# A change to a kernel

A Trainium2 kernel in raw Bass for eight cores. Each change is traced through the code before it is run; then its result is given, and at the end why.

## The inputs

From the reference program:

~~~python
D_MODEL = 1024
BATCH = 1
SEQ = 2048
DEPTH = 1
MIX_WIDTH = D_MODEL
HGRN_WIDTH = D_MODEL // 2
HGRN_EXPAND = 128
HGRN_HEADS = HGRN_WIDTH // HGRN_EXPAND
HGRN_DV = HGRN_WIDTH // HGRN_HEADS
HGRN_CHUNK = 64
FOX_WIDTH = MIX_WIDTH - HGRN_WIDTH
FOX_HEAD_DIM = 64
FOX_HEADS = FOX_WIDTH // FOX_HEAD_DIM
Q_BLOCK = 128
D_FF = 4 * D_MODEL
NORM_EPS = 1e-6
SPLIT_SIZES = (HGRN_WIDTH, HGRN_WIDTH, HGRN_WIDTH, HGRN_WIDTH,
               FOX_WIDTH, FOX_WIDTH, FOX_WIDTH, FOX_HEADS)
IN_COLS = sum(SPLIT_SIZES)
SPLIT_POINTS = tuple(int(v) for v in np.cumsum(SPLIT_SIZES)[:-1])
kernel_name = "hymba_hgrn2_fox_hybrid"
_drawn_inputs = setup_inputs
def setup_inputs(seed: int = 0) -> dict:
    key = jax.random.key(seed)
    ks = jax.random.split(key, 12)
    f32 = jnp.float32
    x = jax.random.normal(ks[0], (BATCH, SEQ, D_MODEL), f32)
    lower_bounds = 0.1 * jax.random.normal(ks[1], (DEPTH, HGRN_WIDTH), f32)
    norm1_w = 1.0 + 0.02 * jax.random.normal(ks[2], (DEPTH, D_MODEL), f32)
    w_in = jax.random.normal(ks[3], (DEPTH, D_MODEL, IN_COLS), f32) * D_MODEL ** -0.5
    fox_f_bias = jax.random.uniform(ks[4], (DEPTH, FOX_HEADS), f32, minval=0.0, maxval=3.0)
    q_norm_w = 1.0 + 0.02 * jax.random.normal(ks[5], (DEPTH, FOX_HEAD_DIM), f32)
    k_norm_w = 1.0 + 0.02 * jax.random.normal(ks[6], (DEPTH, FOX_HEAD_DIM), f32)
    hgrn_norm_w = 1.0 + 0.02 * jax.random.normal(ks[7], (DEPTH, HGRN_DV), f32)
    w_out = jax.random.normal(ks[8], (DEPTH, MIX_WIDTH, D_MODEL), f32) * MIX_WIDTH ** -0.5
    norm2_w = 1.0 + 0.02 * jax.random.normal(ks[9], (DEPTH, D_MODEL), f32)
    w_up = jax.random.normal(ks[10], (DEPTH, D_MODEL, D_FF), f32) * D_MODEL ** -0.5
    w_down = jax.random.normal(ks[11], (DEPTH, D_FF, D_MODEL), f32) * D_FF ** -0.5
    return {"x": x, "lower_bounds": lower_bounds, "norm1_w": norm1_w, "w_in": w_in,
            "fox_f_bias": fox_f_bias, "q_norm_w": q_norm_w, "k_norm_w": k_norm_w,
            "hgrn_norm_w": hgrn_norm_w, "w_out": w_out, "norm2_w": norm2_w,
            "w_up": w_up, "w_down": w_down}
def setup_inputs(seed=0):
    import zlib
    import numpy as np
    out = dict(_drawn_inputs(seed))
    spreads = {}
    factors = {'q_norm_w': 8.0, 'k_norm_w': 8.0, 'hgrn_norm_w': 6.681, 'norm2_w': 3.372}
    for name, (base, spread) in spreads.items():
        noise = np.random.default_rng([zlib.crc32(name.encode()), seed]).standard_normal(out[name].shape)
        drawn = base * np.exp(spread * noise) if base else spread * noise
        out[name] = __import__('jax').numpy.asarray(drawn.astype(out[name].dtype))
    for name, factor in factors.items():
        out[name] = (out[name] * factor).astype(out[name].dtype)
    return out
~~~

## The kernel

This version passes the check below. Parts that the changes do not touch are left out, as marked.

~~~python
from contextlib import ExitStack
import concourse.bass as bass
from concourse import mybir
F32 = mybir.dt.float32
F32R = mybir.dt.float32r
ALU = mybir.AluOpType
ACT = mybir.ActivationFunctionType
AX = mybir.AxisListType
CORES = 8
P = 128
BANK = 512
S = 2048
DM = 1024
DT = DM // P
TT = S // P
OWN = TT // CORES
EARLIER = TT - OWN
HH = 4
FH = 8
FD = 64
# ... lines 21 to 25 left out
LV = 7
# ... lines 27 to 31 left out
FC = DFF // BANK
# ... lines 33 to 45 left out
SLOT = [g % 2 if g <= HF else (g + 1) % 2 if g <= OUT1 else (2, 1, 0)[(g - UP[0]) % 3] for g in range(GROUPS)]
BEFORE = [max((b for b in range(g) if SLOT[b] == SLOT[g]), default=None) for g in range(GROUPS)]
LAST = TT - 2
JOBS = [(g, n) for g in (HQ, HG, FQ, HF0, FK, FV) for n in range(OWN)] + [(g, n) for n in range(OWN, LAST) for g in (FK, FV)]
JOBS += [(g, n) for g in (FK, FV) for n in range(LAST, TT)] + [(HI, n) for n in range(OWN)]
# ... lines 51 to 55 left out
VALUE_COLS = slice(0, BANK // 2), slice(BANK // 2, BANK + FH)
VALUE_BANKS = [(5, 6) if n in (1, TT - 1) else (1, 2) for n in range(TT)]
def accumulators(g, n):
    if g == FV:
        return VALUE_BANKS[n]
    return (FIRST_BANK[g] + n if n < OWN else 7 if n == TT - 1 else 0,)
# ... lines 62 to 67 stand in the diff
PIECES = len(ROWS)
BOTH = PARTS
ROW_AT = [0, S - (BETWEEN + 1) * P]
SMALL = {"lb": BANK, "qk_w": 2 * FD, "hgrn_w": P, "f_bias": FH, "ff": DT * FH, "pad": FH * TT}
SMALL_AT = {name: sum(list(SMALL.values())[:i]) for i, name in enumerate(SMALL)}
def three_pass(nc, out, l_hi, l_lo, r_hi, r_lo, first, last):
    nc.tensor.matmul(out, l_hi, r_hi, start=first, stop=False)
    nc.tensor.matmul(out, l_hi, r_lo, start=False, stop=False)
    return nc.tensor.matmul(out, l_lo, r_hi, start=False, stop=last)
def bcast(row, n):
    return bass.AP(tensor=row.tensor, offset=row.offset, ap=[[0, P], [1, n]])
class Arena:
    def __init__(self, nc, base):
        self.nc, self.next, self.places, self.next_late = nc, (base + 31) // 32 * 32, {}, LATE
    def late(self, name, shape, dt=F32):
        assert self.next_late == LATE or self.next <= LATE
        size = 4
        for n in shape[1:]:
            size *= n
        at, self.next_late = self.next_late, self.next_late + size
        return self.nc.alloc_sbuf_tensor_at(name, shape, dt, offset=at)
# ... lines 89 to 97 left out
class Shared:
    def __init__(self, nc, ctx):
        def sb(name, shape, dt=F32):
            return ctx.enter_context(nc.sbuf_tensor(name, shape, dt))
        def sem(name):
            return ctx.enter_context(nc.semaphore(name))
        self.ident, self.ident_r = sb("ident", [P, P]), sb("ident_r", [P, P], F32R)
        self.later, self.later_r = sb("later", [P, P]), sb("later_r", [P, P], F32R)
        self.ones = sb("ones", [P, P])
        self.carry_r = sb("carry_r", [P, P], F32R)
        self.beyond, self.beyond_r = sb("beyond", [P, P]), sb("beyond_r", [P, P], F32R)
        self.neg_half = sb("neg_half", [P, FH])
        self.eps_fd, self.eps_p, self.eps_dm = (sb(n, [P, cols]) for n, cols in (("eps_fd", FH), ("eps_p", HH), ("eps_dm", 1)))
        self.small, self.one_less = sb("small", [P, sum(SMALL.values())]), sb("one_less", [P, BANK])
        self.lb, self.hgrn_w, self.f_bias = (self.packed(n) for n in ("lb", "hgrn_w", "f_bias"))
        self.qk_w = self.packed("qk_w").rearrange("p (two e) -> p two e", two=2)
        self.ff = self.packed("ff").rearrange("p (d h) -> p d h", d=DT)
        self.pad = self.packed("pad")
        self.w1 = sb("w1", [P, DT])
        raw = sb("raw", [P, PAIRS, 2, BANK])
        self.raw = [raw[:, k] for k in range(PAIRS)]
        self.w_hi = [sb(f"w_hi{k}", [P, DT, cols], F32R) for k, cols in enumerate((BANK, BANK + FH))]
        self.w_lo = [sb(f"w_lo{k}", [P, DT, cols], F32R) for k, cols in enumerate((BANK, BANK + FH))]
        self.rstd = sb("rstd", [P, TT])
        self.g_own, self.v_own, self.fox = (sb(n, [P, OWN, BANK]) for n in ("g_own", "v_own", "fox"))
        self.within, self.q_decayed = sb("within", [P, HH, OWN, P]), sb("q_decayed", [P, HH, OWN * P])
        self.kv, self.decay = sb("kv", [P, HH, P]), sb("decay", [P, HH])
        self.s0, self.s1 = sb("s0", [P, HH, P]), sb("s1", [P, HH, P])
        self.banks = ctx.enter_context(nc.psum_tensor("banks", [P, 8, BANK], F32))
        self.w1_in, self.w1_ready = sem("w1_in"), sem("w1_ready")
        self.first_w_in, self.first_w_hi = sem("first_w_in"), sem("first_w_hi")
        self.raw_in = [sem(f"raw_in{k}") for k in range(SLOTS)]
        (self.w_hi_done, self.w_lo_done, self.acc_ready, self.f_ready, self.i_ready, self.o_ready, self.up_ready,
         self.down_ready, self.small_in, self.pool_made, self.dve_made, self.cum_stored, self.acc_free) = (sem(n) for n in (
             "w_hi_done", "w_lo_done", "acc_ready", "f_ready", "i_ready", "o_ready", "up_ready", "down_ready",
             "small_in", "pool_made", "dve_made", "cum_stored", "acc_free"))
        self.turn_stored, self.v_stored = ([sem(f"{n}_stored{k}") for k in range(2)] for n in ("turn", "v"))
# ... lines 135 to 159 left out
        use = RAW_USES[slot].index((g, k))
# ... lines 161 to 185 left out
def cut_lo(nc, dve, c, g, pairs=range(PAIRS)):
    for k in pairs:
# ... lines 188 to 193 left out
        for j in range(2):
            d = 2 * k + j
            m = nc.vector.scalar_tensor_tensor(c.w_lo[SLOT[g]][:, d, 0:BANK], raw[:, j], c.w1[:, d:d + 1],
                                               c.w_hi[SLOT[g]][:, d, 0:BANK].bitcast(F32), ALU.mult, ALU.subtract)
        m.then_inc(c.w_lo_done, 1)
class Tiles:
    def __init__(self, nc, ctx, arena, x, x_own):
        def sem(name):
            return ctx.enter_context(nc.semaphore("x_" + name))
        self.nc, self.x, self.x_own = nc, x, x_own
        self.raw = arena.put("x_raw", [P, 2, DT, P])
        self.raw_own = arena.put("x_raw_own", [P, PAIRS, OWN, 2, P], over="x_raw")
        self.hi, self.lo = arena.put("x_hi", [P, 2, DT, P], F32R), arena.put("x_lo", [P, 2, DT, P], F32R)
        self.first_in, self.x_in = ([sem(f"{n}{k}") for k in range(count)] for n, count in (("first_in", PAIRS), ("in", 2)))
        self.hi_done, self.lo_done = (sem(n) for n in ("hi_done", "lo_done"))
# ... lines 209 to 238 left out
    def product(self, pe, c, out, g, m, first_use, ds=range(DT)):
        for d in ds:
# ... lines 241 to 243 left out
            if not first_use:
                last = three_pass(self.nc, out, x_hi, x_lo, w_hi, w_lo, d == 0, d == DT - 1)
# ... lines 246 to 252 left out
            if d % 2 == 1:
                c.wait_lo(pe, g, d // 2)
                for e in (d - 1, d):
                    last = self.nc.tensor.matmul(out, self.hi[:, m % 2, e, :], c.w_lo[SLOT[g]][:, e, 0:BANK], start=False,
                                                 stop=e == DT - 1)
        return last
    def product_halves(self, pe, c, outs, g, m, first_use, ds=range(DT)):
        for d in ds:
            self.wait_cut(pe, m, d, ds)
            if first_use and d % 2 == 0:
                c.wait_hi(pe, g, d // 2)
                c.wait_lo(pe, g, d // 2)
            for out, cols in zip(outs, VALUE_COLS):
                last = three_pass(self.nc, out, self.hi[:, m % 2, d, :], self.lo[:, m % 2, d, :], c.w_hi[SLOT[g]][:, d, cols],
                                  c.w_lo[SLOT[g]][:, d, cols], d == 0, d == DT - 1)
        return last
# ... lines 269 to 280 stand in the diff
        self.q_tok, self.f_tok = (arena.put("r_" + n, [P, OWN, BANK], over="r_e", skip=skip)
                                  for n, skip in (("q_tok", 0), ("f_tok", 4 * OWN * BANK)))
# ... lines 283 to 289 stand in the diff
             "mask_step", "blank", "kept", "turned", "turn_out", "lnf_done", "b_done", "eb_done", "d_done", "e_done", "ql_done",
             "k_done", "kl_done", "decay_done", "a_ready", "masked_done", "a_done", "kdt_ready", "kdt_done", "kv_ready", "kv_done"))
# ... lines 292 to 297 stand in the diff
        self.c.wait_lo(pool, RINGED, PAIRS - 1)
        self.nc.gpsimd.memset(self.ql[:], 0.0).then_inc(self.blank, 1)
        self.nc.gpsimd.memset(self.kl[:], 0.0).then_inc(self.blank, 1)
        pool.wait_ge(self.blank, 2)
    def masks(self, pool):
# ... lines 303 to 309 stand in the diff
                                    channel_multiplier=1).then_inc(self.mask_step, 1)
            step += 1
            pool.wait_ge(self.mask_step, step)
# ... lines 313 to 319 stand in the diff
        pool.wait_ge(self.kept, 1)
        nc.gpsimd.memset(self.keep[:].rearrange("p (n w) -> p n w", w=P)[:, :, 0:1], 0.0).then_inc(self.kept, 1)
    def turn_tokens(self, pe, j):
        src = (self.q_tok, self.f_tok)[j // OWN][:, j % OWN]
        pe.wait_ge(self.turn_out, j)
        for h in range(HH):
            m = self.nc.tensor.transpose(self.small_ps[:, h * P:(h + 1) * P], src[:, h * P:(h + 1) * P], self.c.ident[:])
        m.then_inc(self.turned, 1)
    def copy_turned(self, act, j):
        act.wait_ge(self.turned, j + 1)
        dst = (self.q, self.f)[j // OWN][:, :, OWN - 1 - j % OWN, :]
        self.nc.scalar.copy(dst, self.small_ps[:].rearrange("p (h t) -> p h t", h=HH)).then_inc(self.turn_out, 1)
    def act_logs(self, act, h):
        act.wait_ge(self.turn_out, 2 * OWN)
        act.wait_ge(self.b_done, h)
        self.nc.scalar.activation(self.lnf[:], self.flat(self.f, h), ACT.Ln).then_inc(self.lnf_done, 1)
    def act_exponents(self, act, h, levels):
        for lvl in levels:
            act.wait_ge(self.d_done, 8 * h + lvl + 1)
            if lvl < LV:
                ev = self.halves(self.e[:, lvl, :], lvl)
                self.nc.scalar.activation(ev[:, :, 1, :], ev[:, :, 1, :], ACT.Exp)
                self.nc.scalar.activation(ev[:, :, 0, :], ev[:, :, 0, :], ACT.Exp, scale=-1.0).then_inc(self.e_done, 1)
            else:
                self.nc.scalar.activation(self.e[:, LV, :], self.e[:, LV, :], ACT.Exp, scale=-1.0).then_inc(self.e_done, 1)
# ... lines 345 to 349 left out
    def act_key(self, act, h):
        act.wait_ge(self.kdt_ready, h + 1)
        self.nc.scalar.copy(self.kdt[:, h, :], self.small_ps[:, 0:P]).then_inc(self.kdt_done, 1)
    def dve_sums(self, dve, h):
        dve.wait_ge(self.lnf_done, h + 1)
        dve.wait_ge(self.eb_done, h)
        if h == 0:
            dve.wait_ge(self.kept, 2)
        self.nc.vector.tensor_tensor_scan(self.b[:], self.keep[:], self.lnf[:], 0.0, ALU.mult, ALU.add).then_inc(self.b_done, 1)
# ... lines 359 to 364 stand in the diff
        for lvl in levels:
            w2 = 128 >> lvl if lvl < LV else P
            bv = self.b[:].rearrange("p (n w) -> p n w", w=w2)
            at = w2 // 2 - 1 if lvl < LV else P - 1
            self.nc.vector.tensor_tensor(self.e[:, lvl, :].rearrange("p (n w) -> p n w", w=w2), bv,
                                         bv[:, :, at:at + 1].broadcast_to([P, self.WIDTH // w2, w2]), ALU.subtract).then_inc(self.d_done, 1)
    def dve_queries(self, dve, h, levels):
        if h == 0 and levels[0] == 0:
            dve.wait_ge(self.blank, 2)
# ... lines 374 to 380 stand in the diff
                dst, src, by = self.c.q_decayed[:, h, :], self.flat(self.q, h), self.eb[:]
# ... lines 382 to 396 stand in the diff
    def pool_keys(self, pool, h, levels):
        pool.wait_ge(self.k_done, h + 1)
        for lvl in levels:
            pool.wait_ge(self.e_done, 8 * h + lvl + 1)
            if lvl < LV:
                pool.wait_ge(self.a_ready, OWN * h)
                dst, src, by = (self.halves(ap, lvl)[:, :, 0, :] for ap in (self.kl[:, lvl, :], self.k[:], self.e[:, lvl, :]))
            else:
                pool.wait_ge(self.kdt_ready, h)
                dst, src, by = self.kd[:], self.k[:], self.e[:, LV, :]
            self.nc.gpsimd.tensor_tensor(dst, src, by, ALU.mult).then_inc(self.kl_done, 1)
    def pe_levels(self, pe, h, chunk):
        n, t = OWN * h + chunk, slice(chunk * P, (chunk + 1) * P)
        pe.wait_ge(self.ql_done, 8 * h + 8)
# ... lines 411 to 418 stand in the diff
    def pe_states(self, pe):
        pe.wait_ge(self.kdt_done, HH)
        for h in range(HH):
            head = slice(h * P, (h + 1) * P)
            m = self.nc.tensor.matmul(self.small_ps[:, head], self.kdt[:, h, :], self.c.v_own[:, OWN - 1, head], start=True, stop=True)
        m.then_inc(self.kv_ready, 1)
class HeadKeys:
    def __init__(self, nc, ctx, arena, q_in, k_in):
        self.q_in, self.k_in = q_in, k_in
        self.kst, self.q = arena.put("kst", [P, S], F32R), arena.put("q", [P, 2, OWN * P], F32R)
        self.kst_loaded, self.q_loaded = ctx.enter_context(nc.semaphore("kst_loaded")), ctx.enter_context(nc.semaphore("q_loaded"))
    def load_queries(self, sp, h):
        pair, dims = h // 2, slice(h % 2 * FD, (h % 2 + 1) * FD)
        src = self.q_in.rearrange("(part pair) p t -> pair p part t", part=2)[pair][dims]
        for half in range(2):
            sp.dma_start(self.q[half * FD:(half + 1) * FD].bitcast(F32), src).then_inc(self.q_loaded, 16)
# ... lines 435 to 438 left out
                         self.k_in[part * FH // 2 + pair][dims, cols]).then_inc(self.kst_loaded, 16)
def first_pass(nc, c, ctx, block, tiles, arena, head_keys, inp, q_out, k_out, v_out, cum_out):
    def sb(name, shape, dt=F32):
        return arena.put("p_" + name, shape, dt)
    def sem(name):
# ... lines 444 to 456 stand in the diff
    v_stage, cb_t = sb("v_stage", [P, 2, BANK]), sb("cb_t", [P, P])
    sig = sb("sig", [P, OWN, BANK])
    work, normed, turned, qss, qrs = (arena.late("p_" + n, shape, dt) for n, shape, dt in (
        ("work", [P, BANK], F32), ("normed", [P, 2, BANK], F32), ("turned", [P, 2, FH, P], F32R),
        ("qss", [P, FH], F32), ("qrs", [P, FH], F32)))
    ff_hi, ff_ready, lb_step, lb_act = (sem(n) for n in ("ff_hi", "ff_ready", "lb_step", "lb_act"))
    x_squared, ss_step, rstd_done = (sem(n) for n in ("x_squared", "ss_step", "rstd_done"))
    x_tok_in = [sem(f"x_tok_in{k}") for k in range(OWN + 1)]
    squared, sig_done, f_step, weighed, head_sums, head_rstd, normed_done, turn_hi = (sem(n) for n in (
        "squared_heads", "sig_done", "f_step", "weighed", "head_sums", "head_rstd", "normed_done", "turn_hi"))
    turn_ready, turn_out, g_step, gate_read = (sem(n) for n in ("turn_ready", "turn_out", "g_step", "gate_read"))
    gl_dve, gl_act, gl_pe = (sem(n) for n in ("gl_dve", "gl_act", "gl_pe"))
# ... lines 469 to 472 left out
    def part_of(n):
        h, part = divmod(n - OWN, 3)
        return (h, part) if h < HH else (None, None)
    @block.sync
    def _(sp):
# ... lines 478 to 514 left out
        for n in range(OWN, LAST):
# ... lines 516 to 520 left out
        store_turn(TURNS + LAST - 1)
        tiles.load(sp, TT + 1)
        sp.wait_ge(within.a_done, OWN * HH)
# ... lines 524 to 528 left out
        store_turn(TURNS + LAST)
        tiles.load(sp, SECOND)
        load_group(sp, c, inp["weights"], HF, (2, 3))
        store_v(LAST)
# ... lines 533 to 538 left out
    def _(pool):
        def constants():
            made = c.pool_made
            nc.gpsimd.memset(c.ident[:], 0.0).then_inc(made, 1)
            nc.gpsimd.memset(c.later[:], 1.0).then_inc(made, 1)
            nc.gpsimd.memset(c.beyond[:], 0.0).then_inc(made, 1)
            nc.gpsimd.memset(c.ones[:], 1.0).then_inc(made, 1)
# ... lines 546 to 549 left out
            nc.gpsimd.memset(keep[:], 1.0).then_inc(made, 1)
            pool.wait_ge(made, 9)
            nc.gpsimd.affine_select(out=c.ident[:], in_=c.ident[:], compare_op=ALU.not_equal, fill=1.0, base=0,
# ... lines 553 to 557 left out
            nc.gpsimd.memset(keep[:, :, 0:1], 0.0).then_inc(made, 1)
            pool.wait_ge(made, 13)
        def token_rstd(n):
            pool.wait_ge(x_squared, n + 1)
            nc.gpsimd.tensor_tensor(ss[:, n:n + 1], ss[:, n:n + 1], c.eps_dm[:], ALU.add).then_inc(ss_step, 1)
            pool.wait_ge(ss_step, n + 1)
            nc.gpsimd.tensor_tensor(c.rstd[:, n:n + 1], ss[:, n:n + 1], c.neg_half[:, 0:1], ALU.pow).then_inc(rstd_done, 1)
        def rstd_of_heads(g, n):
            i = norm_index(g, n)
            pool.wait_ge(head_sums, i + 1)
            pool.wait_ge(normed_done, i)
            nc.gpsimd.tensor_tensor(qrs[:], qss[:], c.eps_fd[:], ALU.add).then_inc(head_rstd, 1)
            pool.wait_ge(head_rstd, 3 * i + 1)
            nc.gpsimd.tensor_tensor(qrs[:], qrs[:], c.neg_half[:], ALU.pow).then_inc(head_rstd, 1)
            pool.wait_ge(head_rstd, 3 * i + 2)
            nc.gpsimd.tensor_tensor(qrs[:], qrs[:], c.rstd[:, n:n + 1].broadcast_to([P, FH]), ALU.mult).then_inc(head_rstd, 1)
        constants()
        for n in range(OWN):
            token_rstd(n)
        within.keeps(pool)
        for n in range(OWN):
            rstd_of_heads(FQ, n)
        rstd_of_heads(FK, 0)
        within.blank_levels(pool)
        rstd_of_heads(FK, 1)
        token_rstd(OWN)
        for n in range(OWN, TT):
            h, part = part_of(n)
            if part in (0, 1):
                within.pool_keys(pool, h, (within.FIRST, within.SECOND)[part])
            rstd_of_heads(FK, n)
            if n + 1 < TT:
                token_rstd(n + 1)
            if n == OWN + 1:
                within.masks(pool)
    @block.scalar
    def _(act):
        def square_x(n):
            tok = x_tok_1 if n == 1 else x_tok
            act.wait_ge(x_tok_in[min(n, OWN)], 16 * max(1, n - OWN + 1))
            nc.scalar.activation(tok[:], tok[:], ACT.Square, accum_out=ss[:, n:n + 1]).then_inc(x_squared, 1)
        def square_heads(g, n):
            act.wait_ge(rstd_done, n + 1)
            act.wait_ge(c.acc_ready, JOB[(g, n)] + 1)
# ... lines 602 to 608 left out
        def sigmoid(g, n, dst, done, count):
            act.wait_ge(rstd_done, n + 1)
            act.wait_ge(c.acc_ready, JOB[(g, n)] + 1)
            nc.scalar.activation(dst, acc[JOB[(g, n)]], ACT.Sigmoid, scale=c.rstd[:, n:n + 1]).then_inc(done, 1)
# ... lines 613 to 637 left out
        within.copy_turned(act, 0)
# ... lines 639 to 642 left out
        within.copy_turned(act, 1)
# ... lines 644 to 646 left out
        for n in range(OWN):
            act.wait_ge(c.acc_free, JOB[(HF0, n)])
            sigmoid(HF0, n, within.f_tok[:, n], c.acc_free, n)
# ... lines 650 to 657 left out
        within.copy_turned(act, OWN)
        within.copy_turned(act, OWN + 1)
        within.act_logs(act, 0)
# ... lines 661 to 687 left out
        act.wait_ge(gl_pe, 2)
        nc.scalar.copy(cb_t[:], misc[:, P:2 * P]).then_inc(gl_act, 1)
    @block.vector
    def _(dve):
# ... lines 692 to 696 left out
        def recurrence_query(n):
            nc.vector.tensor_scalar(within.q_tok[:, n], bank(HQ, n), c.rstd[:, n:n + 1], float(P) ** -0.5, ALU.mult,
                                    ALU.mult).then_inc(c.acc_free, 1)
        def output_gate(n):
            src = bank(HG, n)
            dve.wait_ge(sig_done, n + 1)
            nc.vector.scalar_tensor_tensor(c.g_own[:, n], src, c.rstd[:, n:n + 1], sig[:, n], ALU.mult, ALU.mult).then_inc(c.acc_free, 1)
            dve.wait_ge(c.acc_free, JOB[(HG, n)] + 1 + 1)
            by_head = c.g_own[:, n].rearrange("p (h e) -> p h e", h=HH)
            nc.vector.tensor_tensor(by_head, by_head, c.hgrn_w[:].unsqueeze(1).broadcast_to([P, HH, P]), ALU.mult).then_inc(g_step, 1)
        def forget(n):
            dst = within.f_tok[:, n]
            dve.wait_ge(c.acc_free, JOB[(HF0, n)] + 1)
            nc.vector.tensor_tensor(dst, dst, c.one_less[:], ALU.mult).then_inc(f_step, 1)
            dve.wait_ge(f_step, 2 * n + 1)
            nc.vector.tensor_tensor(dst, dst, c.lb[:], ALU.add).then_inc(f_step, 1)
        def inputs(n):
            nc.vector.tensor_scalar(c.v_own[:, n], bank(HI, n), c.rstd[:, n:n + 1], None, ALU.mult).then_inc(c.acc_free, 1)
        def weigh_heads(g, n):
            i, w = norm_index(g, n), int(g == FK)
            src = bank(g, n)
# ... lines 718 to 720 left out
            nc.vector.tensor_tensor(heads(normed[:, i % 2]), heads(src), c.qk_w[:, w:w + 1, :].broadcast_to([P, FH, FD]),
                                    ALU.mult).then_inc(c.acc_free, 1)
        def sum_squares(g, n):
# ... lines 724 to 726 left out
            nc.vector.tensor_reduce(qss[:], heads(work[:]), AX.X, ALU.add).then_inc(head_sums, 1)
        def norm_heads(g, n):
# ... lines 729 to 731 left out
            nc.vector.tensor_tensor(heads(normed[:, i % 2]), heads(normed[:, i % 2]), qrs[:].unsqueeze(2).broadcast_to([P, FH, FD]),
                                    ALU.mult).then_inc(normed_done, 1)
# ... lines 734 to 737 left out
        def value(n):
# ... lines 739 to 741 left out
            nc.vector.tensor_scalar(gate[:, :, PLACE[n]], c.banks[:, second, BANK // 2:BANK // 2 + FH], c.rstd[:, n:n + 1], None, ALU.mult).then_inc(gate_read, 1)
            if n >= 2:
                dve.wait_ge(c.v_stored[n % 2], 16 * (n // 2))
            nc.vector.tensor_scalar(v_stage[:, n % 2].rearrange("p (two e) -> p two e", two=2),
                                    c.banks[:, first:second + 1, 0:BANK // 2], c.rstd[:, n:n + 1], None,
                                    ALU.mult).then_inc(c.acc_free, 1)
        def gate_biased():
            dve.wait_ge(gate_read, TT)
            nc.vector.tensor_tensor(gate[:], gate[:], c.f_bias[:].unsqueeze(2).broadcast_to([P, FH, TT]), ALU.add).then_inc(gl_dve, 1)
        def gate_sums():
# ... lines 752 to 756 left out
            flat = [ap[:].rearrange("p h n -> p (h n)") for ap in (sums_in, keep, gate)]
            nc.vector.tensor_tensor_scan(flat[0], flat[1], flat[2], 0.0, ALU.mult, ALU.add).then_inc(gl_dve, 1)
            dve.wait_ge(gl_dve, 4)
            nc.vector.tensor_tensor(sums_ex[:], sums_in[:], gate[:], ALU.subtract).then_inc(gl_dve, 1)
        def gate_padded():
            dve.wait_ge(gl_pe, 1)
            nc.vector.tensor_tensor(cb[:], c.pad, misc[:, 0:P], ALU.subtract).then_inc(gl_dve, 1)
# ... lines 764 to 766 left out
        def lower_bounds_left():
            dve.wait_ge(lb_step, 2)
            nc.vector.tensor_tensor(c.one_less[:], c.one_less[:], c.lb[:], ALU.mult).then_inc(lb_step, 1)
# ... lines 770 to 772 left out
            nc.vector.tensor_scalar(c.one_less[:], c.lb[:], -1.0, 1.0, ALU.mult, ALU.add).then_inc(lb_step, 1)
            dve.wait_ge(lb_step, 5)
        dve.wait_ge(c.w1_in, 16)
        nc.vector.tensor_scalar(c.w1[:], c.w1[:], float(DM) ** 0.5, None, ALU.mult).then_inc(c.w1_ready, 1)
# ... lines 777 to 782 left out
        for dst, src in ((c.ident_r, c.ident), (c.later_r, c.later), (c.beyond_r, c.beyond)):
            nc.vector.tensor_copy(dst[:], src[:]).then_inc(c.dve_made, 1)
        nc.vector.tensor_copy(c.carry_r[:], c.later[:]).then_inc(c.dve_made, 1)
        dve.wait_ge(c.dve_made, 4)
        nc.vector.tensor_copy(c.carry_r[0:1, :], c.ones[0:1, :]).then_inc(c.dve_made, 1)
        cut_lo(nc, dve, c, FQ)
        dve.wait_ge(c.small_in, 16)
        nc.vector.tensor_scalar(c.qk_w[:, 0, :], c.qk_w[:, 0, :], -1.0, None, ALU.mult).then_inc(c.dve_made, 1)
        nc.vector.tensor_scalar(c.qk_w[:, 1, :], c.qk_w[:, 1, :], float(FD) ** 0.5, None, ALU.mult).then_inc(c.dve_made, 1)
        nc.vector.tensor_scalar(c.hgrn_w[:], c.hgrn_w[:], float(P) ** 0.5, None, ALU.mult).then_inc(c.dve_made, 1)
        nc.vector.tensor_tensor(c.one_less[:], c.lb[:], c.lb[:], ALU.subtract).then_inc(lb_step, 1)
        nc.vector.tensor_tensor(c.ff, c.ff, c.w1[:].unsqueeze(2).broadcast_to([P, DT, FH]), ALU.mult).then_inc(c.dve_made, 1)
# ... lines 795 to 831 left out
        for n in range(OWN, TT):
            h, part = part_of(n)
            if part == 0:
                within.dve_sums(dve, h)
            if part in (0, 1):
                within.dve_differences(dve, h, (within.FIRST, within.SECOND)[part])
# ... lines 838 to 841 left out
            if part in (0, 1):
                within.dve_queries(dve, h, (within.FIRST, within.SECOND)[part])
            done = (h, 0) if part == 2 else ((n - OWN) // 3 - 1, 1) if n >= OWN + 3 and (n - OWN) % 3 == 0 else None
            if done:
                within.dve_masked(dve, *done)
# ... lines 847 to 850 left out
            if done:
                within.dve_within(dve, *done)
            if n < LAST:
# ... lines 854 to 856 left out
        value(LAST)
        low_turn(TURNS + TT - 1)
        value(TT - 1)
        gate_biased()
        tiles.cut_lo(dve, TT + 1)
        gate_sums()
        cut_lo(nc, dve, c, HF, (0,))
        inputs(0)
# ... lines 865 to 870 stand in the diff
        within.dve_states(dve)
    @block.tensor
    def _(pe):
        def job(g, n, ds=range(DT)):
            j = JOB[(g, n)]
            if ds[0] == 0 and LEFT[j] is not None:
                pe.wait_ge(c.acc_free, LEFT[j] + 1)
            if g == FV:
                m = tiles.product_halves(pe, c, [c.banks[:, bank, 0:cols.stop - cols.start] for bank, cols in zip(VALUE_BANKS[n], VALUE_COLS)],
# ... lines 880 to 884 left out
        def turn(r):
            pe.wait_ge(normed_done, r + 1)
            if r >= 2:
                pe.wait_ge(turn_out, r - 1)
            for pair in range(PAIRS):
                at = slice(pair * P, (pair + 1) * P)
                m = nc.tensor.transpose(turn_ps[:, r % 2, at], normed[:, r % 2, at], c.ident[:])
# ... lines 892 to 897 stand in the diff
        for _ in range(WARMING):
            nc.tensor.matmul(turn_ps[:, 0, 0:P], c.ones[:], c.ones[:], start=True, stop=True)
        for g, k in PAIR_ORDER[:PAIRS * (FK + 1)]:
            for n in range(OWN):
                job(g, n, range(2 * k, 2 * k + 2))
            if (g, k) == (FQ, 2):
                pe.wait_ge(c.pool_made, 13)
                pe.wait_ge(c.acc_free, JOB[(HQ, 0)] + 1)
                within.turn_tokens(pe, 0)
            elif (g, k) == (HF0, 1):
                pe.wait_ge(c.acc_free, JOB[(HQ, 1)] + 1)
                within.turn_tokens(pe, 1)
# ... lines 910 to 918 left out
        within.turn_tokens(pe, OWN)
        job(FV, 1, range(DT // 2, DT))
        pe.wait_ge(f_step, 4)
        within.turn_tokens(pe, OWN + 1)
        for n in range(OWN, LAST):
# ... lines 924 to 926 left out
            if part == 2:
                within.pe_levels(pe, h, 0)
                within.pe_key(pe, h)
            job(FV, n)
            if part == 2:
                within.pe_levels(pe, h, 1)
        for n in range(LAST, TT):
            if n == TT - 1:
                pe.wait_ge(within.kdt_done, HH)
            job(FK, n)
            turn(TURNS + n - 1)
        job(FV, LAST)
        pe.wait_ge(within.masked_done, OWN * HH)
# ... lines 940 to 947 left out
        tiles.product(pe, c, c.banks[:, 0], HF, SECOND, True, range(DT // 4))
        pe.wait_ge(gl_dve, 6)
        nc.tensor.transpose(misc[:, P:2 * P], cb[:], c.ident[:]).then_inc(gl_pe, 1)
        tiles.product(pe, c, c.banks[:, 0], HF, SECOND, True, range(DT // 4, DT // 2))
        pe.wait_ge(c.acc_free, len(JOBS))
        within.pe_states(pe)
ST_RING = 3
STEPS = 2 * FH
MIXES = [[(t, d) for d in (4, 5, 6)] for t in (0, 1)] + [[(t, d) for d in range(4)] for t in (1, 0)] + [[(0, 7), (1, 7)]]
# ... lines 957 to 962 left out
def second_pass(nc, c, ctx, block, tiles, arena, head_keys, inp, v_in, cum_in, out):
    def sb(name, shape, dt=F32, over=None, skip=0):
        return arena.put("a_" + name, shape, dt, over=over and "a_" + over, skip=skip)
    def sem(name):
        return ctx.enter_context(nc.semaphore("a_" + name))
# ... lines 968 to 997 left out
    sig_done, f_step, f_done, key_done, ln_done, lnf_hi_done, lnf_lo_done, e_ready, e_done, kd_done, state_done, v_done = (
        sem(n) for n in ("sig_done", "f_step", "f_done", "key_done", "ln_done", "lnf_hi_done", "lnf_lo_done", "e_ready",
                         "e_done", "kd_done", "state_done", "v_done"))
    (cb_loaded, v_loaded, v_hi, v_cut, s_ready, scored, p_ready, t_ready, t_hi, t_lo, pv_done, o_copied,
     fold_ready, folded, recip_done, fin) = (sem(n) for n in (
         "cb_loaded", "v_loaded", "v_hi", "v_cut", "s_ready", "scored", "p_ready", "t_ready",
         "t_hi", "t_lo", "pv_done", "o_copied", "fold_ready", "folded", "recip_done", "fin"))
    first_done, carried, total_ready, total_read, newer_read = (sem(n) for n in (
        "first_done", "carried", "total_ready", "total_read", "newer_read"))
    (s0_done, s1_done, rec_ready, rec_squared, rec_summed, rec_root, mixed, mt_ready, mt_hi_done, mt_lo_done, x_in, w2_in, added,
     weighed, squared, rstd_step, h_ready, ht_hi_done, ht_lo_done, relu_done, sq_done, u_hi_done, u_lo_done, down_last, out_ready,
     out_stored) = (sem(n) for n in (
# ... lines 1010 to 1026 left out
    def _(sp):
# ... lines 1028 to 1031 left out
        def load_values(pair):
            if pair >= 1:
                sp.wait_ge(v_cut, 2 * pair)
            src = v_in[:, :, 2 * FD * pair:2 * FD * (pair + 1)].rearrange("t p (two e) -> p t two e", two=2)
            sp.dma_start(v_raw[:], src).then_inc(v_loaded, 16)
# ... lines 1037 to 1068 left out
    def _(pool):
# ... lines 1070 to 1077 left out
        def decayed_key(s):
            if 0 <= s < EARLIER:
                pool.wait_ge(e_done, s + 1)
                pool.wait_ge(key_done, s + 1)
                nc.gpsimd.tensor_tensor(kd[:], key[:, s % 2], kd[:], ALU.mult).then_inc(kd_done, 1)
# ... lines 1083 to 1086 left out
        def head_roots(i):
            pool.wait_ge(rec_summed, i + 1)
            nc.gpsimd.tensor_tensor(rec_rstd[:, i], rec_ss[:, i], c.eps_p[:], ALU.add).then_inc(rec_root, 1)
            pool.wait_ge(rec_root, 2 * i + 1)
            nc.gpsimd.tensor_tensor(rec_rstd[:, i], rec_rstd[:, i], c.neg_half[:, 0:HH], ALU.pow).then_inc(rec_root, 1)
# ... lines 1092 to 1105 left out
    def _(act):
# ... lines 1107 to 1124 left out
        def total_of_between():
            act.wait_ge(total_ready, 1)
            nc.scalar.activation(between[:], e_ps[:, 0:HH], ACT.Exp).then_inc(total_read, 1)
# ... lines 1128 to 1151 left out
        def high_mix(j):
            act.wait_ge(mt_ready, j + 1)
            act.wait_ge(c.i_ready, EARLIER)
            src = ring("mix", 0, j)[:, 0:len(MIXES[j]) * P].rearrange("p (n t) -> p n t", t=P)
            nc.scalar.copy(mix_block(mt_hi, j), src).then_inc(mt_hi_done, 1)
# ... lines 1157 to 1256 left out
    def _(dve):
        def forget(s):
            if s < EARLIER:
                dve.wait_ge(sig_done, s + 1)
                nc.vector.tensor_tensor(f[:], f[:], c.one_less[:], ALU.mult).then_inc(f_step, 1)
                dve.wait_ge(f_step, s + 1)
                nc.vector.tensor_tensor(f[:], f[:], c.lb[:], ALU.add).then_inc(f_done, 1)
# ... lines 1264 to 1266 left out
                nc.vector.tensor_scalar(key[:, s % 2], f[:], -1.0, 1.0, ALU.mult, ALU.add).then_inc(key_done, 1)
        def inputs(s):
            if s < EARLIER:
# ... lines 1270 to 1272 left out
                nc.vector.tensor_scalar(v[:, s % 2], acc[1][:], c.rstd[:, OWN + s:OWN + s + 1], None, ALU.mult).then_inc(v_done, 1)
# ... lines 1274 to 1294 left out
        def finish(h):
# ... lines 1296 to 1299 left out
            dst = c.fox[:, :, h * FD:(h + 1) * FD]
            nc.vector.tensor_copy(dst, two[:, :, 0]).then_inc(folded, 1)
            dve.wait_ge(folded, 2 * h + 1)
            nc.vector.tensor_tensor(dst, dst, two[:, :, 1], ALU.add).then_inc(folded, 1)
            dve.wait_ge(recip_done, h + 1)
            dve.wait_ge(folded, 2 * h + 2)
            nc.vector.tensor_tensor(dst, dst, recip[:, h, :].unsqueeze(2).broadcast_to([P, OWN, FD]), ALU.mult).then_inc(fin, 1)
        def low_mix(j):
            dve.wait_ge(mt_hi_done, j + 1)
            src = ring("mix", 0, j)[:, 0:len(MIXES[j]) * P].rearrange("p (n t) -> p n t", t=P)
            nc.vector.tensor_tensor(mix_block(mt_lo, j), src, mix_block(mt_hi, j).bitcast(F32), ALU.subtract).then_inc(mt_lo_done, 1)
# ... lines 1311 to 1314 left out
        def carry_total(s):
            if 1 <= s < EARLIER:
# ... lines 1317 to 1319 left out
                if s == BETWEEN:
                    nc.vector.tensor_tensor(so_far, e_ps[0:1, :], so_far, ALU.add).then_inc(carried, 1)
                else:
                    dve.wait_ge(ln_done, s + 1)
                    nc.vector.tensor_tensor(lnf[0:1, :], e_ps[0:1, :], so_far, ALU.add).then_inc(carried, 1)
        def newer_state():
            dve.wait_ge(s0_done, 1)
            for h in range(HH):
                nc.vector.scalar_tensor_tensor(c.kv[:, h, :], c.s0[:, h, :], c.decay[:, h:h + 1], c.kv[:, h, :], ALU.mult,
                                               ALU.add).then_inc(s1_done, 1)
            dve.wait_ge(s1_done, HH)
            dve.wait_ge(total_read, 1)
            for h in range(HH):
                nc.vector.scalar_tensor_tensor(c.s1[:, h, :], c.kv[:, h, :], between[:, h:h + 1], c.s1[:, h, :], ALU.mult,
                                               ALU.add).then_inc(s1_done, 1)
        def sum_heads(i):
            dve.wait_ge(rec_squared, i + 1)
            nc.vector.tensor_reduce(rec_ss[:, i], junk[:].rearrange("p (h e) -> p h e", h=HH), AX.X, ALU.add).then_inc(rec_summed, 1)
        def gated(i):
# ... lines 1339 to 1341 left out
            for h in range(HH):
                head = slice(h * P, (h + 1) * P)
                nc.vector.scalar_tensor_tensor(mix[:, t, head], rec_ps[t][:, head], rec_rstd[:, i, h:h + 1], c.g_own[:, t, head],
                                               ALU.mult, ALU.mult).then_inc(mixed, 1)
        def add(j):
# ... lines 1347 to 1349 left out
            nc.vector.tensor_tensor(y[:, t, cols(k)], x[:, t, cols(k)], out_ps[t, k][:], ALU.add).then_inc(added, 1)
            dve.wait_ge(added, j + 1)
            dve.wait_ge(w2_in, 16)
            nc.vector.tensor_tensor(yw[:, t, cols(k)], y[:, t, cols(k)], w2[:, cols(k)], ALU.mult).then_inc(weighed, 1)
# ... lines 1354 to 1359 left out
        def roots():
            dve.wait_ge(squared, len(QUARTERS))
            nc.vector.tensor_tensor(rstd_sq[:], ss[:, :, 0], ss[:, :, 1], ALU.add).then_inc(rstd_step, 1)
            dve.wait_ge(rstd_step, 1)
            nc.vector.tensor_scalar(rstd_sq[:], rstd_sq[:], 1.0 / DM, EPS, ALU.mult, ALU.add).then_inc(rstd_step, 1)
            dve.wait_ge(rstd_step, 2)
            nc.vector.reciprocal(rstd_sq[:], rstd_sq[:]).then_inc(rstd_step, 1)
        def hidden(b):
            dve.wait_ge(relu_done, b + 1)
            nc.vector.tensor_tensor(relu[:, b % 2, :], relu[:, b % 2, :], relu[:, b % 2, :], ALU.mult).then_inc(sq_done, 1)
# ... lines 1370 to 1456 left out
        for j, (t, k) in enumerate(QUARTERS):
            dve.wait_ge(down_last, j + 1)
            nc.vector.scalar_tensor_tensor(y[:, t, cols(k)], out_ps[t, k][:], rstd_sq[:, t:t + 1], y[:, t, cols(k)], ALU.mult,
                                           ALU.add).then_inc(out_ready, 1)
    @block.tensor
    def _(pe):
# ... lines 1463 to 1552 left out
        def recurrence(i):
# ... lines 1554 to 1557 left out
            else:
                pe.wait_ge(s1_done, 2 * HH)
# ... lines 1560 to 1566 left out
        def turn_mix(j):
            bank_free(("mix", 0, j))
            if 2 <= j < 4:
                pe.wait_ge(mixed, HH * (j - 1))
            else:
                pe.wait_ge(fin, 6 if j < 2 else FH)
            for i, (t, d) in enumerate(MIXES[j]):
                src = mix[:, t, d * P:(d + 1) * P] if d < HH else c.fox[:, t, (d - HH) * P:(d - HH + 1) * P]
                m = nc.tensor.transpose(ring("mix", 0, j)[:, i * P:(i + 1) * P], src, c.ident[:])
            m.then_inc(mt_ready, 1)
        def project(t, k, *ds):
            g = OUT0 + k
            if ds[0] == HH:
                if k == 0:
                    pe.wait_ge(v_done if t else sig_done, EARLIER)
                else:
                    pe.wait_ge(mixed, HH * (OWN - t))
# ... lines 1584 to 1618 left out
        def down(f_group):
            g = DOWN[f_group]
            last = f_group == FC - 1
# ... lines 1622 to 1733 left out
def build(nc, inp, out):
    with ExitStack() as ctx:
# ... lines 1736 to 1740 left out
        arena = Arena(nc, nc.sbuf_base)
# ... lines 1742 to 1746 left out
        arena.next = after_tiles
        first_pass(nc, c, ctx, block, tiles, arena, head_keys, inp, q, k, v, cum.rearrange("h (n t) -> (h n) t", t=P))
        arena.next = after_keys
# ... lines 1750 to 1764 left out
def kernel(x, lower_bounds, norm1_w, w_in, fox_f_bias, q_norm_w, k_norm_w, hgrn_norm_w, w_out, norm2_w, w_up, w_down):
# ... lines 1766 to 1778 left out
    for core in range(CORES):
        newest = core + CORES
# ... lines 1781 to 1801 left out
~~~

## The check

Each version is built for the chip and then run in the instruction-level simulator with its race detector on. The run must end, and the outputs must be finite and agree with the reference within bounds. A version can fail by a data race, a semaphore race, a deadlock, NaN or inf, wrong values, a read of memory that it has not written, or a refusal by the build. The simulator fills memory that was never written with NaN and refuses most reads of bytes that still belong to an earlier tile. The race detector takes semaphore waits and drains, with what follows from them, as order. Queue order serves between TensorE's matmuls and transposes, except in the row-tile case below; on another engine it does not order a compute instruction's write after an earlier compute instruction's read, whatever the distance. It also counts as data races, when nothing orders them, two engines on one PSUM bank and 32-partition quadrant, reads included; two matmuls from different row tiles of one tiling mode into one bank and quadrant; and two Pool instructions in which different Q7 cores both read or both write the same 16 partitions, the cores being counted from each operand's start partition. A wait on an engine's compute instruction covers its earlier compute instructions. Most reads of SBUF or PSUM bytes last written under another tensor's name are refused, padding included.

## Change 1, to the kernel above

~~~diff
--- before.py
+++ after.py
@@ -62,6 +62,7 @@
 ACC = [accumulators(g, n) for g, n in JOBS]
 LEFT = [max((i for i in range(j) if set(ACC[i]) & set(ACC[j])), default=None) for j in range(len(JOBS))]
 PARTS = S // BANK
+LAST_AT = 2 * P
 WARMING = 24
 PLACE = [0, BETWEEN + 1, *range(1, BETWEEN + 1), *range(BETWEEN + 2, TT)]
 ROWS = [(0, part) for part in range(PARTS)] + [(1, part) for part in range(PARTS // 2, PARTS)]
@@ -269,12 +270,14 @@
 class WithinOwn:
     WIDTH = OWN * P
     FIRST, SECOND = range(4), range(4, LV + 1)
-    def __init__(self, nc, c, ctx, arena, level_ps, small_ps, kdt):
+    MASKED = range(1, LV)
+    def __init__(self, nc, c, ctx, arena, level_ps, small_ps, last_ps, kdt, last):
         def sem(name):
             return ctx.enter_context(nc.semaphore("r_" + name))
         def sb(name, shape):
             return arena.put("r_" + name, shape)
-        self.nc, self.c, self.level_ps, self.small_ps, self.kdt = nc, c, level_ps, small_ps, kdt
+        self.nc, self.c, self.level_ps, self.small_ps, self.last_ps, self.kdt, self.last = nc, c, level_ps, small_ps, last_ps, kdt, last
+        self.last_done, self.last_ready = sem("last_done"), sem("last_ready")
         self.q, self.f = sb("q", [P, HH, OWN, P]), sb("f", [P, HH, OWN, P])
         self.lnf, self.b, self.eb, self.k, self.kd = (sb(n, [P, self.WIDTH]) for n in ("lnf", "b", "eb", "k", "kd"))
         self.e, self.ql, self.kl = (sb(n, [P, levels, self.WIDTH]) for n, levels in (("e", LV + 1), ("ql", LV), ("kl", LV)))
@@ -283,7 +286,7 @@
         spare = arena.put("r_spare", [P, EXTRA, 2, BANK], over="r_ql")
         assert 4 * EXTRA * 2 * BANK <= 2 * 4 * LV * self.WIDTH
         c.raw += [spare[:, k] for k in range(EXTRA)]
-        self.keep, self.mask, self.masked = sb("keep", [P, self.WIDTH]), sb("mask", [P, LV + 1, P]), sb("masked", [P, LV + 1, P])
+        self.keep, self.mask, self.masked = sb("keep", [P, self.WIDTH]), sb("mask", [P, LV, P]), sb("masked", [P, LV, P])
         (self.mask_step, self.blank, self.kept, self.turned, self.turn_out, self.lnf_done, self.b_done, self.eb_done, self.d_done, self.e_done,
          self.ql_done, self.k_done, self.kl_done, self.decay_done, self.a_ready, self.masked_done, self.a_done, self.kdt_ready,
          self.kdt_done, self.kv_ready, self.kv_done) = (sem(n) for n in (
@@ -292,6 +295,9 @@
     def halves(self, ap, lvl):
         w = 64 >> lvl
         return ap.rearrange("p (n two w) -> p n two w", two=2, w=w)
+    def from_middle(self, ap, lvl):
+        w = 64 >> lvl
+        return ap.rearrange("p (n w) -> p n w", w=2 * w)[:, :, w - 1:2 * w]
     def flat(self, ap, h):
         return ap[:, h].rearrange("p c t -> p (c t)")
     def blank_levels(self, pool):
@@ -303,7 +309,7 @@
         nc, step = self.nc, 1
         nc.gpsimd.memset(self.mask[:], 1.0).then_inc(self.mask_step, 1)
         pool.wait_ge(self.mask_step, 1)
-        for lvl in range(1, LV):
+        for lvl in self.MASKED:
             w2 = 128 >> lvl
             m = self.mask[:, lvl, :].rearrange("p (n w) -> p n w", w=w2)
             nc.gpsimd.affine_select(out=m, in_=m, compare_op=ALU.is_ge, fill=0.0, base=0, pattern=[[-w2, P // w2], [0, w2]],
@@ -313,7 +319,6 @@
             nc.gpsimd.affine_select(out=m, in_=m, compare_op=ALU.is_ge, fill=0.0, base=w2 - 1, pattern=[[w2, P // w2], [0, w2]],
                                     channel_multiplier=-1).then_inc(self.mask_step, 1)
             step += 1
-        nc.gpsimd.tensor_copy(self.mask[:, LV, :], self.c.ident[:]).then_inc(self.mask_step, 1)
     def keeps(self, pool):
         nc = self.nc
         nc.gpsimd.memset(self.keep[:], 1.0).then_inc(self.kept, 1)
@@ -359,6 +364,8 @@
         dve.wait_ge(self.kl_done, 8 * h)
         dve.wait_ge(self.a_ready, OWN * h)
         self.nc.vector.tensor_scalar(self.k[:], self.flat(self.f, h), -1.0, 1.0, ALU.mult, ALU.add).then_inc(self.k_done, 1)
+        dve.wait_ge(self.k_done, h + 1)
+        self.dve_last_product(h)
         dve.wait_ge(self.b_done, h + 1)
     def dve_differences(self, dve, h, levels):
         dve.wait_ge(self.ql_done, 8 * h)
@@ -374,7 +381,7 @@
         for lvl in levels:
             if lvl < LV:
                 dve.wait_ge(self.e_done, 8 * h + lvl + 1)
-                dst, src, by = (self.halves(ap, lvl)[:, :, 1, :] for ap in (self.ql[:, lvl, :], self.flat(self.q, h), self.e[:, lvl, :]))
+                dst, src, by = (self.from_middle(ap, lvl) for ap in (self.ql[:, lvl, :], self.flat(self.q, h), self.e[:, lvl, :]))
             else:
                 dve.wait_ge(self.eb_done, h + 1)
                 self.nc.vector.tensor_copy(self.c.decay[:, h:h + 1], self.eb[:, P - 1:P]).then_inc(self.decay_done, 1)
@@ -382,15 +389,24 @@
             self.nc.vector.tensor_tensor(dst, src, by, ALU.mult).then_inc(self.ql_done, 1)
     def dve_masked(self, dve, h, chunk):
         n = OWN * h + chunk
-        dve.wait_ge(self.mask_step, 2 * LV)
+        dve.wait_ge(self.mask_step, 1 + 2 * len(self.MASKED))
         dve.wait_ge(self.a_ready, n + 1)
         dve.wait_ge(self.a_done, n)
-        self.nc.vector.tensor_tensor(self.masked[:], self.level_ps[:], self.mask[:], ALU.mult).then_inc(self.masked_done, 1)
+        self.nc.vector.tensor_tensor(self.masked[:], self.level_ps[:, 0:LV], self.mask[:], ALU.mult).then_inc(self.masked_done, 1)
     def dve_within(self, dve, h, chunk):
         n = OWN * h + chunk
         dve.wait_ge(self.masked_done, n + 1)
         self.nc.vector.tensor_reduce(self.c.within[:, h, chunk, :], self.masked[:].rearrange("p l t -> p t l"), AX.X,
                                      ALU.add).then_inc(self.a_done, 1)
+    def dve_last_product(self, h):
+        newest = (ap.rearrange("p (c t) -> p c t", t=P)[:, :, P - 1] for ap in (self.k[:], self.flat(self.q, h)))
+        self.nc.vector.tensor_tensor(self.last[:, h], *newest, ALU.mult).then_inc(self.last_done, 1)
+    def dve_last(self, dve):
+        dve.wait_ge(self.last_ready, 1)
+        dve.wait_ge(self.a_done, OWN * HH)
+        dst = self.c.within[:, :, :, P - 1]
+        self.nc.vector.scalar_tensor_tensor(dst, self.last_ps.rearrange("p (h c) -> p h c", h=HH), self.c.ident[:, P - 1:P], dst,
+                                            ALU.mult, ALU.add)
     def dve_states(self, dve):
         dve.wait_ge(self.kv_ready, 1)
         self.nc.vector.tensor_copy(self.c.kv[:].rearrange("p h e -> p (h e)"), self.small_ps[:]).then_inc(self.kv_done, 1)
@@ -411,8 +427,12 @@
         pe.wait_ge(self.kl_done, 8 * h + 8)
         pe.wait_ge(self.masked_done, n)
         for lvl in range(LV):
-            self.nc.tensor.matmul(self.level_ps[:, lvl, :], self.kl[:, lvl, t], self.ql[:, lvl, t], start=True, stop=True)
-        self.nc.tensor.matmul(self.level_ps[:, LV, :], self.k[:, t], self.q[:, h, chunk, :], start=True, stop=True).then_inc(self.a_ready, 1)
+            m = self.nc.tensor.matmul(self.level_ps[:, lvl, :], self.kl[:, lvl, t], self.ql[:, lvl, t], start=True, stop=True)
+        m.then_inc(self.a_ready, 1)
+    def pe_last(self, pe):
+        pe.wait_ge(self.last_done, HH)
+        self.nc.tensor.matmul(self.last_ps, self.c.ones[:], self.last[:].rearrange("p h c -> p (h c)"), start=True,
+                              stop=True).then_inc(self.last_ready, 1)
     def pe_key(self, pe, h):
         pe.wait_ge(self.kdt_done, h)
         self.nc.tensor.transpose(self.small_ps[:, 0:P], self.kd[:, 0:P], self.c.ident[:]).then_inc(self.kdt_ready, 1)
@@ -444,13 +464,14 @@
         return ctx.enter_context(nc.semaphore("p_" + name))
     level_ps, small_ps = c.banks[:, 5:7].rearrange("p b (l t) -> p (b l) t", t=P), c.banks[:, 7]
     kdt = arena.late("p_kdt", [P, HH, P])
-    within = WithinOwn(nc, c, ctx, arena, level_ps, small_ps, kdt)
+    misc = c.banks[:, VALUE_BANKS[LAST][1]]
+    within = WithinOwn(nc, c, ctx, arena, level_ps, small_ps, misc[:, LAST_AT:LAST_AT + HH * OWN], kdt,
+                       arena.late("p_last", [P, HH, OWN]))
     ff_hi_at, ff_lo_at = (w[SLOT[FV]][:, :, BANK:BANK + FH] for w in (c.w_hi, c.w_lo))
     x_tok, ss = sb("x_tok", [P, DM]), sb("ss", [P, TT])
     x_tok_1 = arena.put("p_x_tok_1", [P, DM], over="r_f_tok")
     acc = [c.banks[:, banks[0]] for banks in ACC]
     turn_ps = c.banks[:, 3:5]
-    misc = c.banks[:, VALUE_BANKS[LAST][1]]
     gate, soft, sums_in, sums_ex = (sb(n, [P, FH, TT]) for n in ("gate", "soft", "sums_in", "sums_ex"))
     keep = sb("keep", [P, FH, TT])
     cb = sb("cb", [P, P])
@@ -865,6 +886,7 @@
         cut_lo(nc, dve, c, HF, (1,))
         tiles.cut_lo(dve, SECOND)
         gate_padded()
+        within.dve_last(dve)
         cut_lo(nc, dve, c, HF, (2,))
         inputs(1)
         cut_lo(nc, dve, c, HF, (3,))
@@ -892,6 +914,7 @@
             m.then_inc(turn_ready, 1)
         def gate_products():
             pe.wait_ge(gl_dve, 5)
+            within.pe_last(pe)
             nc.tensor.matmul(misc[:, 0:P], c.later[:], gate[:].rearrange("p h n -> p (h n)"), start=True, stop=False)
             nc.tensor.matmul(misc[:, 0:P], c.ones[:], sums_ex[:].rearrange("p h n -> p (h n)"), start=False, stop=True).then_inc(gl_pe, 1)
         pe.wait_ge(c.pool_made, 4)
~~~

### Trace

1. The diff, hunk by hunk.
- `LAST_AT = 2 * P` = 256 is a column offset.
- `WithinOwn` gains `MASKED = range(1, LV)`, and its `__init__` gains `last_ps`, `last`, and the semaphores `last_done` and `last_ready`.
- `mask` and `masked` go from `LV + 1` = 8 planes to 7.
- `from_middle` is a view of columns w-1 to 2w-1 in each block of 2w.
- `masks` loses the ident copy.
- `dve_sums` gains a wait on `k_done` and `dve_last_product`.
- `dve_queries` uses `from_middle` in place of the upper half.
- `dve_masked` waits for 13 and reads 7 planes.
- `dve_last` is new: it reads PSUM and adds into `within[..., P - 1]`.
- `pe_levels` loses the k×q matmul. `pe_last` is new.
- `first_pass` moves `misc` up, and passes `misc[:, 256:264]` and `p_last`.
- The DVE stream calls `dve_last` after `gate_padded`; the PE stream calls `pe_last` in `gate_products`.

2. Mask counts. `masks` does one memset, then two `affine_select` for each of the levels 1 to 6: 1 + 12 = 13. The new wait is `1 + 2 * len(self.MASKED)` = 13. The old wait of 14 included the copy. The increment left after each select and the waits `pool.wait_ge(self.mask_step, step)` keep their steps. Closed.

3. Shapes. `level_ps[:, 0:LV]` is [P, 7, P], as are `mask` and `masked`. The reduce over `p t l` takes seven planes. `from_middle` gives [P, n, w+1] for `ql`, for `q` and for `e`, so the three operands agree. At level 6, w = 1 and the slice is 0:2, the whole row.

4. Does DVE read finished values at column w-1 of `e`? ACT writes the upper half first, then the lower half with `scale=-1.0`, and that second one carries `.then_inc(self.e_done, 1)`. The wait `8 * h + lvl + 1` covers both. Pool now reads the same lower half at the same time, and these two reads of SBUF, one by DVE and one by Pool, need no order. Before the next head rewrites `e`, `dve_sums` has waited for `kl_done` 8h and `dve_differences` for `ql_done` 8h. `ql` is rewritten only after `a_ready` reaches OWN·h. Closed.

5. What do the levels now sum? At column w-1, e = exp(-(b - b)) = 1, so `ql` = q there. `kl` holds all lower-half columns 0 to w-1, so this target receives every source 0 to w-1 of its block. Take w = 2 (level 5), target 1: sources 0 and 1. Level 6 (w = 1) has target 1 in its upper half with source 0 as before. Source 0 is therefore counted twice for target 1. For target 63, level 0 gives sources 0 to 63 while level 1 gives 0 to 31, level 2 gives 32 to 47, and so on.

6. Could the mask remove the doubles? The two selects keep p - w2·n >= 0 and w2 - 1 + w2·n - p >= 0, which is only "source in the same block as the target". Level 0 stays all ones. Neither drops source 0 for target 1. Every odd target other than 127 gets source t-1 and perhaps more doubled. The decay factor of the previous token is a sigmoid output, around one half, so the extra is of the size of the sum itself. The values in `within` are finite and wrong.

7. `dve_last_product`: k is written by DVE and `dve.wait_ge(self.k_done, h + 1)` follows. `flat(self.q, h)` was written by ACT copies. ACT's log follows `turn_out` 2·OWN, and its `lnf_done` h+1 is waited on at the head of `dve_sums`. `last[:, h]` is [P, 2], like both inputs. All of `last` is written over four heads before `last_done` = 4, which `pe_last` awaits; head 3 comes at n = 11. No deadlock there. Growth in the late region is 32 bytes, and a few KiB of masks go.

8. `pe_last` in PSUM. LAST = 14, so `VALUE_BANKS[14]` = (1, 2) and `misc` is bank 2, columns 256 to 263 for `last_ps`. Those columns held the gate logits of tile 14. `value(LAST)` read them before `gate_biased`, and PE waits for `gl_dve` 5. The ones-matmul is complete in itself. The next matmul with `start=True` at columns 0 to 127 clears only written bits, not data. `c.ident[:, P-1:P]` is 1 on partition 127 alone, so the diagonal of target 127 is added once. Legal: one PSUM tensor input and fp32.

9. Who else is in bank 2 when `dve_last` reads it? The DVE order is `gate_padded()` and then `within.dve_last(dve)`. `gate_padded` waits for `gl_pe` 1 and writes `cb` with `.then_inc(gl_dve, 1)`. The count: `gate_sums` waits for 4 after its scan, the subtraction makes 5, and `gate_padded` makes 6. PE has `pe.wait_ge(gl_dve, 6)` and then `nc.tensor.transpose(misc[:, P:2 * P], cb[:], c.ident[:]).then_inc(gl_pe, 1)`, a write into bank 2 on all partitions.

10. Is that transpose ordered with the read in `dve_last`? Value 6 is posted by the instruction in front of `dve_last`, so PE's wait does not cover it. `dve_last` waits only for `last_ready` 1 and `a_done` 8. Neither says anything about `gl_pe` 2, and `dve_last` has no increment that PE could wait on. Between PE's wait and the transpose there is no other instruction. The columns differ (256 to 263 against 128 to 255), but bank and quadrants are the same. The Trainium skill's PSUM page states that TensorE writing and VectorE reading one bank and quadrant collide whichever columns are touched. Nothing closes this.

11. A second pair: ACT does `act.wait_ge(gl_pe, 2)` and copies `misc[:, P:2 * P]`. That read is not ordered with the DVE read of bank 2 either, and reads against reads count. Before the change, DVE's last visit to bank 2 was `gate_padded` itself, which `gl_dve` 6 covered.

12. The add into `c.within` has no increment of its own, but later DVE increments, such as that in `inputs(1)`, cover it for waits by PE. `a_done` 8 orders it after the reduces.

13. Weighing. Two faults stand: the doubled sources (finite, wrong on every schedule), and the unordered accesses to PSUM bank 2 by `dve_last` against the `cb` transpose and ACT's copy. The missing order is certain from the printed waits, and it is met in the run, before any comparison of outputs. The forecast is a data race on bank 2; were it not reported, the values would fail.

Verdict before the run: it fails with a data race (chance of passing: 2 in 100).

### Result

The version failed with a data race.

~~~text
PsumBankConflict: PSUM bank conflict (core 0): PE WRITE(banks) and the earlier DVE READ(banks) both use PSUM bank 2, partitions 0-31, and nothing orders them: the earlier instruction is DVE instruction #315 and engine PE is only synchronized with DVE instructions through #314.
Prior Instruction I-1873 : DVE TensorScalarPtr wait:S[r_a_done]>=8 out=[dt.float32@within_set+127:[[1024, 128], [128, 8]]] in=[dt.float32@banks_set+1280:[[4096, 128], [1, 8]], dt.float32@ident_set+127:[[128, 128], [1, 1]], dt.float32@within_set+127:[[1024, 128], [128, 8]]] op0=AluOpType.mult reverse0=False op1=AluOpType.add reverse1=False apply_transpose=False is_tensor_scalar_addr=False is_scalar_tensor_tensor=True is_tensor_tensor_scan=False negate_second_output=False 
Current Instruction I-3714 :  PE Matmult wait:S[p_gl_dve]>=6 out=[dt.float32@banks_set+1152:[[4096, 128], [1, 128]]] in=[dt.float32@ident_set:[[128, 128], [1, 128]], dt.float32@p_cb_82_set:[[128, 128], [1, 128]]] start_tensor_calc=True stop_tensor_calc=True is_transpose=True tile_size=(128, 128) tile_position=(0, 0)  update:S[p_gl_pe]++1
~~~

## Trying a fix

Steps 9 to 11 found it: DVE #315 is `dve_last`, while `p_gl_dve` 6 covers only #314, `gate_padded`. Read first, after `gl_pe` 1, since `last_ready` precedes the gate matmuls. Steps 5 and 6 found the doubled sources: column w-1 of every level's mask must be identity.

~~~diff
--- before.py
+++ after.py
@@ -320,4 +320,9 @@
                                     channel_multiplier=-1).then_inc(self.mask_step, 1)
             step += 1
+        pool.wait_ge(self.mask_step, step)
+        for lvl in range(LV):
+            w = 64 >> lvl
+            middle = (ap.rearrange("p (n w) -> p n w", w=2 * w)[:, :, w - 1:w] for ap in (self.mask[:, lvl, :], self.c.ident[:]))
+            nc.gpsimd.tensor_copy(*middle).then_inc(self.mask_step, 1)
     def keeps(self, pool):
         nc = self.nc
@@ -390,5 +395,5 @@
     def dve_masked(self, dve, h, chunk):
         n = OWN * h + chunk
-        dve.wait_ge(self.mask_step, 1 + 2 * len(self.MASKED))
+        dve.wait_ge(self.mask_step, 1 + 2 * len(self.MASKED) + LV)
         dve.wait_ge(self.a_ready, n + 1)
         dve.wait_ge(self.a_done, n)
@@ -886,6 +891,7 @@
         cut_lo(nc, dve, c, HF, (1,))
         tiles.cut_lo(dve, SECOND)
+        dve.wait_ge(gl_pe, 1)
+        within.dve_last(dve)
         gate_padded()
-        within.dve_last(dve)
         cut_lo(nc, dve, c, HF, (2,))
         inputs(1)
~~~

The wait for `gl_pe` 1 puts the read after both gate matmuls, and `gl_dve` 6 now comes from a later DVE instruction, so the transpose and ACT's copy follow the read. The masks count 1 + 12 + 7 = 20, which DVE awaits. Each target but 127 takes its diagonal once, and 127 takes it from `dve_last`. What remains is the shifted layout: `p_last` moves later buffers, and overlays in left-out lines could race. Chance of passing: 82 in 100.

The patched version passed the check.

The run confirms that the patched version is free of reported races and agrees with the reference within bounds; it was not run on a chip. The new order and the new masks are both cures, but no run tested either alone, so that the doubled sources would have failed the check is not shown. Given up is the freedom of the `cb` subtraction to run before the DVE read of `last_ps`; the masks gain seven small copies. The change's aim is kept.

## Why change 1 failed

The deciding rule is in the Trainium skill's PSUM page: TensorE writing and VectorE reading one bank and quadrant collide, disjoint columns included. By that page an overlap on the chip raises `PSUM_COLLISION` and mostly gives the reader wrong data. That outcome is not run.

Before the change, `gate_padded` was the last DVE visit to the bank ahead of the transpose, and its own increment released PE.

The trace in hindsight. The forecast was right. Steps 9 and 10 decided it: 4 + 1 + 1 = 6, with the read after the sixth increment. The failing run settles that pair; ACT's pair in step 11 is not shown by the run, but holds from the code.

Step 7 is false in "a few KiB of masks go": one 512-byte plane leaves each of `mask` and `masked`, 1 KiB per partition.

Steps 5 and 6 name a second fault, doubled sources, which the code supports but no run shows. The patched version does not have it: copying the identity into each level's column w-1 leaves only source = target, and every target except 127 is such a column at exactly one level. The size in step 6, "around one half", is an estimate and rests partly on left-out lines for the lower bounds.

To carry over. When a read of a PSUM bank is inserted beside a compute instruction whose increment releases another engine into that bank, check that the read comes before that increment, that the other engine also waits for an increment on the read itself or on a later compute instruction of its engine, or that some other wait or drain orders the two, such as the reading engine's wait for the other engine's access. This holds wherever the two share a 32-partition quadrant of the bank, whatever columns each touches.
